# A change to a kernel

A Trainium2 kernel in raw Bass. Each change is traced through the code before it is run; then its result is given, and at the end why.

## The inputs

From the reference program:

~~~python
D_MODEL = 1024
BATCH = 1
SEQ = 1024
DEPTH = 1
CONV_DIM = D_MODEL
CONV_KERNEL = 31
POOL_DIM = D_MODEL
POOL_WINDOWS = (2, 4, 8, 16)
N_POOL_GROUPS = len(POOL_WINDOWS)
POOL_GROUP_DIM = POOL_DIM // N_POOL_GROUPS
POOL_OUT_GROUP_DIM = D_MODEL // N_POOL_GROUPS
D_FF = 2816
FFN_KERNEL = 3
IN_COLS = 2 * CONV_DIM + POOL_DIM + 2 * D_MODEL
EPS = 1e-6
kernel_name = "hybrid_gated_conformer_pool_block"
_drawn_inputs = setup_inputs
def setup_inputs(seed: int = 0) -> dict:
    key = jax.random.key(seed)
    ks = jax.random.split(key, 20)
    f32 = jnp.float32
    nrm = lambda k, shape: jax.random.normal(k, shape, f32)
    L, D = DEPTH, D_MODEL
    return {
        "x": nrm(ks[0], (BATCH, SEQ, D)),
        "w_in": nrm(ks[1], (L, D, IN_COLS)) * D ** -0.5,
        "b_in": nrm(ks[2], (L, IN_COLS)) * 0.02,
        "conv_dw_w": nrm(ks[3], (L, CONV_KERNEL, CONV_DIM)) * CONV_KERNEL ** -0.5,
        "conv_dw_b": nrm(ks[4], (L, CONV_DIM)) * 0.02,
        "conv_ln_g": 1.0 + 0.05 * nrm(ks[5], (L, CONV_DIM)),
        "conv_ln_b": 0.02 * nrm(ks[6], (L, CONV_DIM)),
        "conv_w_out": nrm(ks[7], (L, CONV_DIM, D)) * CONV_DIM ** -0.5,
        "pool_w": nrm(ks[8], (L, N_POOL_GROUPS, POOL_GROUP_DIM, POOL_OUT_GROUP_DIM)) * POOL_GROUP_DIM ** -0.5,
        "pool_scale": 1.0 + 0.05 * nrm(ks[9], (L, D)),
        "mix_w_out": nrm(ks[10], (L, D, D)) * D ** -0.5,
        "norm_mix": 1.0 + 0.05 * nrm(ks[11], (L, D)),
        "ffn_w_up": nrm(ks[12], (L, D, 2 * D_FF)) * D ** -0.5,
        "ffn_dw_w": nrm(ks[13], (L, FFN_KERNEL, 2 * D_FF)) * FFN_KERNEL ** -0.5,
        "ffn_dw_b": nrm(ks[14], (L, 2 * D_FF)) * 0.02,
        "ffn_w_down": nrm(ks[15], (L, D_FF, D)) * D_FF ** -0.5,
        "norm_ffn": 1.0 + 0.05 * nrm(ks[16], (L, D)),
        "norm_final": 1.0 + 0.05 * nrm(ks[17], (D,)),
    }
def setup_inputs(seed=0):
    import zlib
    import numpy as np
    out = dict(_drawn_inputs(seed))
    spreads = {}
    factors = {'b_in': 6.445,
     'conv_dw_b': 4.413,
     'conv_ln_g': 2.858,
     'conv_ln_b': 8.0,
     'ffn_dw_b': 4.066,
     'pool_scale': 3.492,
     'norm_ffn': 2.711}
    for name, (base, spread) in spreads.items():
        noise = np.random.default_rng([zlib.crc32(name.encode()), seed]).standard_normal(out[name].shape)
        drawn = base * np.exp(spread * noise) if base else spread * noise
        out[name] = __import__('jax').numpy.asarray(drawn.astype(out[name].dtype))
    for name, factor in factors.items():
        out[name] = (out[name] * factor).astype(out[name].dtype)
    return out
~~~

## The kernel

This version passes the check below. Parts that the changes do not touch are left out, as marked.

~~~python
EPS = 1e-6
P = 128
SEQ = 1024
HALF = SEQ // 2
PARTS = 4
PART = SEQ // PARTS
DM = 1024
KT = DM // P
TAPS = 31
PHASE = (TAPS + 1) // 2
PAD = PHASE - 1
WINDOWS = (2, 4, 8, 16)
NG = len(WINDOWS)
WPAD = max(WINDOWS)
D_FF = 2816
FT = D_FF // P
CH = 8 * P
PLAIN = 2
BLOCK = 4 * HALF
# ... lines 20 to 27 left out
START = tuple((x[0], int(x[1])) for x in (
# ... lines 29 to 33 left out
CHUNK, TURN = {}, {}
for _kind, _i in in_order():
    if _kind != "m":
        CHUNK[_kind, _i] = len(CHUNK)
    if _kind != "v":
        TURN[_kind, _i] = sum(2 if k == "m" else 1 for k, _ in TURN)
# ... lines 40 to 64 left out
def before_in_ring(n):
    d = n - FIRST_DOWN
    if d < EXTRA_AT:
        return n - RING + 1
# ... lines 69 to 80 stand in the diff
    f32, f32r = mybir.dt.float32, mybir.dt.float32r
# ... lines 82 to 87 stand in the diff
    with ctx:
        def sb(name, cols, dt=f32):
            return ctx.enter_context(nc.sbuf_tensor(name, [P, cols], dt))
        def two_views(name_f32, name_f32r, cols):
# ... lines 92 to 94 left out
        def sem(name):
            return ctx.enter_context(nc.semaphore(name))
        def sems(*names):
            return [sem(n) for n in names]
        TS = KT * SEQ
        h_hi, h_lo = sb("h_hi", TS, f32r), sb("h_lo", TS, f32r)
        res = sb("res", TS)
        cv, cv_r = two_views("cv", "cv_r", TS)
        ga, ga_r = two_views("ga", "ga_r", TS)
        raw = sb("raw", 2 * CH)
        w_hi, w_lo = sb("w_hi", 2 * CH, f32r), sb("w_lo", 2 * CH, f32r)
        GLW = 2 * (PAD + HALF)
        tmp = sb("tmp", 2 * GLW + 2 * SEQ + WPAD)
# ... lines 108 to 110 left out
        eps = sb("eps", 1)
        small = sb("small", 64)
        mean_w = sb("mean_w", P)
        ps = ctx.enter_context(nc.psum_tensor("ps", [P, 4 * SEQ], f32))
        def slot(n, a=0, b=SEQ):
            return ps[:, n * SEQ + a:n * SEQ + b]
        def bank(n, a=0, b=HALF):
            return ps[:, n * HALF + a:n * HALF + b]
        def tile(t, i, a=0, b=SEQ):
            return t[:, bass.ds(i * SEQ + a, b - a)]
        def span(h):
            return h * HALF, (h + 1) * HALF
        def part(p):
            return p * PART, (p + 1) * PART
        def par1(name, i):
            return par[:, bass.ds(i + _cols[name], 1)]
        csum = tmp[:, 2 * GLW:2 * GLW + SEQ]
        sgb = tmp[:, 2 * GLW + SEQ:2 * GLW + 2 * SEQ]
        def apart(t):
            return t.rearrange("p (m t) -> p t m", t=2)
        def planes(t):
            return t.rearrange("p (t m) -> p t m", t=2)
        def together(t):
            return t.rearrange("p (t m) -> p m t", t=2)
        def glu(c, odd, delay=0):
            return tmp[:, bass.ds((c % 2) * GLW + odd * (PAD + HALF) + PAD - delay, HALF)]
        def glu_planes(c):
            return planes(tmp[:, bass.ds((c % 2) * GLW, GLW)])[:, :, PAD:]
        def glu_both(c, delay=0):
            return cv[:, bass.ds(c * SEQ + PAD - delay, HALF)]
        sq = [tmp[:, i * GLW:i * GLW + SEQ] for i in range(2)]
# ... lines 142 to 159 left out
        def moving(h_t, m_t, name, k):
            if name[0] == "T":
                at = (int(name[1]) - 1) * BLOCK + k * HALF
# ... lines 163 to 178 left out
        def g_tile(h_t, m_t, f):
            i = f % G_SLOTS
            name, k = G_HOME[i // 2], 2 * (i % 2)
            if name[0] == "T":
                at = (int(name[1]) - 1) * BLOCK + k * HALF
                return m_t[:, at:at + SEQ].rearrange("p (k n) -> p k n", k=2)
# ... lines 185 to 194 stand in the diff
                return w_hi[:, n * CH:(n + 1) * CH], w_lo[:, n * CH:(n + 1) * CH]
            a = (n - 2) * 2 * CH
            return ga_r[:, a:a + CH], ga_r[:, a + CH:a + 2 * CH]
        nf_total = tmp[:, 2 * SEQ:3 * SEQ]
        nf_sq = [tmp[:, 3 * SEQ + i * HALF:3 * SEQ + (i + 1) * HALF] for i in range(2)]
        nf_diag = [tmp[:, a:b] for a, b in FINAL]
        nf_scale = tmp[:, SEQ:SEQ + PART]
        XW = WPAD + SEQ
        px = [cv[:, 6 * SEQ:6 * SEQ + XW], ga[:, 6 * SEQ:6 * SEQ + XW]]
        pst = [tmp[:, 2 * GLW + SEQ:2 * GLW + SEQ + XW], res[:, 6 * SEQ:6 * SEQ + XW]]
        pw_raw = res[:, 4 * SEQ:6 * SEQ]
        pp_hi = [ga_r[:, i * SEQ:(i + 1) * SEQ] for i in range(2)]
        pp_lo = [ga_r[:, (2 + i) * SEQ:(3 + i) * SEQ] for i in range(2)]
        GW = 4 * P
        pw_hi = [ga_r[:, (4 + i) * SEQ:(4 + i) * SEQ + GW] for i in range(2)]
# ... lines 210 to 239 stand in the diff
        t_sum, t_hi, t_lo = sems("t_sum", "t_hi", "t_lo")
        f_raw = [sem(f"f_raw{i}") for i in range(2)]
        f_sum, f_whi, f_wlo, f_used = sems("f_sum", "f_whi", "f_wlo", "f_used")
        f_v1, f_post = sems("f_v1", "f_post")
        f_acca, f_accb, f_ca1, f_ca, f_cb1, f_cb, f_gelu, f_g = sems(
            "f_acca", "f_accb", "f_ca1", "f_ca", "f_cb1", "f_cb", "f_gelu", "f_g")
        g_kept = [sem(f"g_kept{i}") for i in range(3)]
        g_back = [sem(f"g_back{i}") for i in range(2)]
# ... lines 248 to 254 stand in the diff
        def wait(eng, s, v):
            if not (isinstance(v, int) and v <= 0):
                eng.wait_ge(s, v)
        def out_of(turn):
            return 2 * turn + 2
# ... lines 260 to 282 stand in the diff
                for s in range(2):
                    sp.wait_ge(w_split, 2 * i + s - 1)
                    sp.dma_start(raw[:, s * CH:(s + 1) * CH],
                                 wstream[bass.ds((2 * i + s) * P, P), :]).then_inc(raw_loaded[s], 16)
            o_d = outT.rearrange("(k p) n -> p k n", p=P)
            def ffn_weights(b, dst, n):
                sp.wait_ge(f_wlo, n)
                sp.dma_start(dst, wffn[b * P:(b + 1) * P, :]).then_inc(f_raw[b % 2], 16)
            def keep_g(p):
                sp.wait_ge(f_g, p + 1)
                sp.dma_start(g_dram[p * P:(p + 1) * P, :], acc_b[p % 3]).then_inc(g_kept[p % 3], 16)
            def load_g(f):
                sp.wait_ge(g_kept[f % 3], 16 * (f // 3 + 1))
                if f >= 2:
                    sp.wait_ge(g_lo, f - 1)
                sp.dma_start(g_in[f % 2], g_dram[f * P:(f + 1) * P, :]).then_inc(g_back[f % 2], 16)
            sp.wait_ge(bc_done, n2[1]["nth"])
            sp.dma_start(raw_ffn[0], wffn[0:P, :]).then_inc(f_raw[0], 16)
            keep_g(0)
            sp.wait_ge(t_lo, 3)
            sp.dma_start(raw_ffn[1], wffn[P:2 * P, :]).then_inc(f_raw[1], 16)
# ... lines 304 to 306 left out
            first = FT - PLAIN
# ... lines 308 to 347 left out
            sp.wait_ge(out_stored, 16 * 9)
        @block.gpsimd
        def _(pool):
            pool.memset(mean_w[:, :], 1.0 / DM).then_inc(consts, 1)
            pool.memset(eps[:, :], EPS).then_inc(consts, 1)
# ... lines 353 to 357 left out
            def split(n, s, i):
                pool.wait_ge(raw_loaded[s], 16 * (i + 1))
                wait(pool, w_used, n - 3 if isinstance(n, int) and n < N_FIRST + 2 else n - 1)
                pool.sem_inc(split_go, 1)
                r, hi, lo = (t[:, s * CH:(s + 1) * CH] for t in (raw, w_hi, w_lo))
                pool.tensor_scalar(hi, r, 1.0, 0.0, ALU.mult, ALU.add).then_inc(w_hi_done, 1)
                pool.wait_ge(w_hi_done, n + 1)
                pool.tensor_tensor(lo, r, hi.bitcast(f32), ALU.subtract).then_inc(w_split, 1)
            def beside(what, i):
# ... lines 367 to 376 stand in the diff
                    pool.wait_ge(cv_done, i + 1)
                    wait(pool, cs_done, i)
                    pool.tensor_tensor(csum, csum, tile(cv, i), ALU.add).then_inc(cs_done, 1)
                if what == "gb":
                    pool.wait_ge(s1_out, out_of(TURN["b", i]))
                    pool.tensor_tensor(tile(res, i), sgb, tile(res, i), ALU.mult).then_inc(gb_done, 1)
                if what == "lo":
                    wait(pool, pool_mm, 2 * i)
                    for j in range(2):
                        pool.wait_ge(p_hi, 2 * i + j + 1)
                        pool.tensor_tensor(pp_lo[j], px[j][:, WPAD:], pp_hi[j].bitcast(f32), ALU.subtract).then_inc(p_lo, 1)
                if what == "w":
                    pool.wait_ge(pw_loaded, 16)
                    wait(pool, pool_mm, 2 * (i - 1))
                    r = pw_raw[:, i * GW:(i + 1) * GW]
                    pool.tensor_scalar(pw_hi[i % 2], r, 1.0, 0.0, ALU.mult, ALU.add).then_inc(pw_hi_done, 1)
# ... lines 393 to 399 stand in the diff
                pool.wait_ge(w_hi_done, n + 1)
                pool.tensor_tensor(lo, r, hi.bitcast(f32), ALU.subtract).then_inc(w_split, 1)
            def low_halves(z, a, b, bufs, ks=range(1, KT, 2)):
                for k in ks:
                    pool.wait_ge(z["hi"], k + 1)
# ... lines 405 to 412 stand in the diff
                for x in BESIDE.get(n, ()):
                    beside(x[:-1], int(x[-1]))
            def splits(i0, i1):
# ... lines 416 to 420 left out
            for n in range(FIRST_LOW, N_FFN):
                split(n, n % 2, n // 2)
                low_halves(n2[0], *span(0), None, (2 * (n - FIRST_LOW) + 1,))
            for n in range(N_FFN, N_FFN + 2):
                split(n, n % 2, n // 2)
            for n in range(N_FFN + 2, NCHUNKS):
                s = n % 2
                pool.wait_ge(raw_loaded[s], 16 * (n // 2 + 1))
                pool.wait_ge(w_used, N_FFN)
                hi, lo = up_kept(cv_r, s), up_kept(ga_r, s)
                pool.tensor_scalar(hi, raw[:, s * CH:(s + 1) * CH], 1.0, 0.0, ALU.mult, ALU.add).then_inc(w_hi_done, 1)
                pool.wait_ge(w_hi_done, n + 1)
                pool.tensor_tensor(lo, raw[:, s * CH:(s + 1) * CH], hi.bitcast(f32), ALU.subtract).then_inc(w_split, 1)
            low_halves(n2[1], *span(1), None)
            def w_low(n, src):
                pool.wait_ge(f_whi, n + 1)
                hi = ring_part(w_hi, h_hi, cv_r, ring_slot(n))
                lo = ring_part(w_lo, h_lo, ga_r, ring_slot(n))
# ... lines 439 to 441 left out
            for p in range(PLAIN, FT):
# ... lines 443 to 462 left out
                pool.tensor_tensor(w12, w_sum[1], w12, ALU.add).then_inc(f_sum, 1)
# ... lines 464 to 471 left out
            pool.wait_ge(nf[2]["sq"], 4)
            last = [tile(res, k, *FINAL[2]) for k in range(KT - BY_POOL, KT)]
            for j in range(BY_POOL):
                pool.tensor_scalar(last[j], last[j], par1("norm_final", KT - BY_POOL + j), None, ALU.mult).then_inc(last_gain, 1)
            pool.wait_ge(last_scale, 1)
            for j in range(BY_POOL):
                pool.wait_ge(last_gain, j + 1)
                pool.tensor_tensor(last[j], last[j], nf_scale, ALU.mult).then_inc(last_out, 1)
# ... lines 480 to 524 stand in the diff
            def read_out(turn, second, second_val, out_ap, func, **kw):
                for h in range(2):
                    act.wait_ge(*((s1_half, turn + 1) if h == 0 else (second, second_val)))
                    hold(turn)
# ... lines 529 to 545 stand in the diff
                                   ACT.Sigmoid, bias=par1("b_in", KT + c)).then_inc(s1_out, 1)
            def gate_a(c, turn, n):
                read_out(turn, w_used, n + 1, tile(ga, c), ACT.Sigmoid, bias=par1("b_in", 3 * KT + c))
            def gate_b(c, turn, n):
                wait(act, gb_done, c)
                if isinstance(c, int) and c == 0:
                    act.wait_ge(p_mean, 2 * NG)
                read_out(turn, w_used, n + 1, sgb, ACT.Sigmoid, bias=par1("b_in", 4 * KT + c))
            def pool_in(t, turn, n):
                wait(act, p_lo, 2 * (t // 2))
                read_out(turn, w_used, n + 1, px[t % 2][:, WPAD:], ACT.Identity, bias=par1("b_in", 2 * KT + t))
            def pool_hi(g):
                for j in range(2):
                    act.wait_ge(p_mean, 2 * g + j + 1)
                    wait(act, pool_mm, 2 * g)
                    act.activation(pp_hi[j], px[j][:, WPAD:], ACT.Copy).then_inc(p_hi, 1)
            def pool_out(g, turn):
                for m in range(2):
# ... lines 564 to 578 stand in the diff
                    value(i, CHUNK[kind, i])
                else:
                    handlers[kind](i, TURN[kind, i], CHUNK[kind, i])
                if (kind, i) in hi_after:
                    pool_hi(hi_after[kind, i])
# ... lines 584 to 588 left out
            def ln_squares(c0, c1):
                for c in range(c0, c1):
                    act.wait_ge(ln["d"], c + 1)
                    wait(act, ln["sum"], c - 1)
                    act.activation(sq[c % 2], tile(cv, c), ACT.Square).then_inc(ln["sq"], 1)
# ... lines 594 to 598 left out
            def ln_silu(c0, c1):
                for c in range(c0, c1):
                    act.wait_ge(ln["n"], c + 1)
# ... lines 602 to 608 left out
            act.activation(tile(ga, KT - 1), slot(0), ACT.Sigmoid, bias=par1("b_in", 4 * KT - 1)).then_inc(s1_out, 2)
# ... lines 610 to 636 left out
                act.activation(tile(h_hi, k, *span(h)), tile(res, k, *span(h)), ACT.Copy).then_inc(n2[h]["hi"], 1)
# ... lines 638 to 647 left out
            def t_high(name, n_sum, src):
# ... lines 649 to 651 left out
                at = int(name[1]) - 1
                act.activation(four(cv_r, 2 * at), src, ACT.Copy).then_inc(t_hi, 1)
            def first_a(p, need):
# ... lines 655 to 657 left out
                act.activation(acc_a[p % 3], slot(2 * (p % 2)), ACT.Identity, bias=par1("ffn_b", p),
                               scale=par1("ffn_w", p * 3 + 2)).then_inc(f_acca, 1)
            def first_b(p, need):
# ... lines 661 to 663 left out
                act.activation(acc_b[p % 3], slot(2 * (p % 2) + 1), ACT.Identity, bias=par1("ffn_b", p + FT),
                               scale=par1("ffn_w", (p + FT) * 3 + 2)).then_inc(f_accb, 1)
# ... lines 666 to 676 left out
            def pair_high(p, j):
# ... lines 678 to 680 left out
                at, sums = {P1: (0, 0), P6: (None, 2), P5: (None, 1), P7: (2, 3), P2: (1, 0), P4: (3, 0), P3: (1, 4)}[j]
# ... lines 682 to 762 left out
            for m in range(4):
                act.wait_ge(dn_ev, KT + m + 1)
                wait(act, half_sum, m - 1)
                act.activation(nf_total if m == 0 else tmp[:, 3 * SEQ:4 * SEQ], tile(res, m), ACT.Square).then_inc(half_sq, 1)
            act.wait_ge(half_sum, 3)
            for f in range(len(FINAL)):
                n = FINAL[f][1] - FINAL[f][0]
                for m in range(4):
                    t = 4 * f + m
                    act.wait_ge(x2_done, t + 1)
                    if t >= 2:
                        act.wait_ge(nf[(t - 2) // 4]["sum"], (t - 2) % 4 + 1)
                    act.activation(nf_sq[t % 2][:, 0:n], tile(res, 4 + m, *FINAL[f]), ACT.Square).then_inc(nf[f]["sq"], 1)
# ... lines 776 to 778 left out
            act.wait_ge(bc_done, nf[2]["nth"] + 1)
            act.activation(nf_scale, bank(1, 0, PART), ACT.Copy).then_inc(last_scale, 1)
        @block.vector
        def _(dve):
            n_inverted = [0]
            def invert(z, std, dst, n=HALF // P):
                dve.wait_ge(std_done, z["nth"])
                dve.reciprocal(small[:, std + n:std + 2 * n], small[:, std:std + n]).then_inc(inverted, 1)
                n_inverted[0] += 1
                dve.wait_ge(inverted, n_inverted[0])
# ... lines 789 to 855 stand in the diff
            both = both_w[:, :].rearrange("p (c t) -> p c t", c=KT)
# ... lines 857 to 867 stand in the diff
                for u in range(PHASE):
                    if u == at:
                        between()
                    back = PHASE - 1 - u
                    sums = [(acc_b, glu_both(c, back), both_w[:, bass.ds(c * PHASE + u, 1)]),
                            (acc_e, glu(c, 0, back), par1("conv_w", c * TAPS + 2 * u))]
                    if back:
                        sums.append((acc_o, glu(c, 1, back - 1), par1("conv_w", c * TAPS + 2 * u + 1)))
                    for acc, x, w in sums:
                        if u == 0:
                            dve.tensor_scalar(acc, x, w, None, ALU.mult).then_inc(conv_tap, 1)
                        else:
                            dve.wait_ge(conv_tap, base + n - 2)
                            out = x if acc is acc_o and back == 1 else acc
                            dve.scalar_tensor_tensor(out=out, in0=x, scalar=w, in1=acc, op0=ALU.mult,
                                                     op1=ALU.add).then_inc(conv_tap, 1)
                        n += 1
                even, odd = (cv[:, bass.ds(c * SEQ + i * HALF, HALF)] for i in range(2))
                bias = par1("conv_b", c)
                dve.wait_ge(conv_tap, base + n)
                dve.tensor_tensor(odd, acc_b, glu(c, 1), ALU.subtract).then_inc(conv_last, 1)
# ... lines 889 to 898 left out
            def pool_mean(g):
                w = WINDOWS[g]
                for j in range(2):
                    dve.wait_ge(s1_out, out_of(TURN["p", 2 * g + j]))
                    src, d, n = px[j], 1, 0
                    while d < w:
                        added(dve.tensor_tensor(pst[n][:, WPAD:], src[:, WPAD:], src[:, WPAD - d:WPAD - d + SEQ], ALU.add))
                        src, d, n = pst[n], 2 * d, 1 - n
# ... lines 907 to 979 left out
                                      tile(h_hi, k - 1, *span(h)).bitcast(f32), ALU.subtract).then_inc(z["lo_v"], 1)
# ... lines 981 to 1005 left out
            def t_low(name, n, src):
                dve.wait_ge(t_hi, n)
                at = 2 * (int(name[1]) - 1)
# ... lines 1009 to 1021 left out
            def gate(p):
                dve.wait_ge(f_gelu, p + 1)
                dve.wait_ge(f_cb, p + 1)
                dve.tensor_tensor(acc_b[p % 3], acc_a[p % 3], acc_b[p % 3], ALU.mult).then_inc(f_g, 1)
# ... lines 1026 to 1112 left out
                dve.tensor_tensor(nf_total[:, a:b], nf_total[:, a:b], nf_sq[(4 * f + m) % 2][:, 0:b - a], ALU.add).then_inc(nf[f]["sum"], 1)
# ... lines 1114 to 1134 left out
        def _(pe):
            def three(out, a_hi, a_lo, b_hi, b_lo, start, stop, onto=False):
                nc.tensor.matmul(out, a_hi, b_lo, start=start, stop=False, skip_group_check=onto)
                nc.tensor.matmul(out, a_lo, b_hi, start=False, stop=False, skip_group_check=onto)
                return nc.tensor.matmul(out, a_hi, b_hi, start=False, stop=stop, skip_group_check=onto)
# ... lines 1140 to 1171 left out
            def mean_of(dst, src, wait_for, done):
                pe.wait_ge(*wait_for)
                nc.tensor.matmul(dst, mean_w[:, :], src, start=True, stop=True).then_inc(done, 1)
# ... lines 1175 to 1182 left out
            def broadcast(z, dst, src):
                n = src.shape[-1]
                pe.wait_ge(diag_done, z["diags"] + n // P)
                for a in range(0, n, HALF):
                    b = min(a + HALF, n)
                    last = nc.tensor.matmul(dst[:, a:b], ones[:, :], src[:, a:b], start=True, stop=True)
                last.then_inc(bc_done, 1)
            def low_of(z, shared):
                if not shared:
# ... lines 1192 to 1252 stand in the diff
                for h in range(2):
                    wait(pe, s1_out, 2 * turn + h - 1)
                    last = half_tile(s, slot(1, *span(h)), h, h_hi, h_lo)
                    last.then_inc(w_used if h else s1_half, 1)
            def value(c, n, s):
                wait(pe, val_out, c)
                project(n, s, 0, h_hi, h_lo)
            def pool_map(g, turn):
                pe.wait_ge(pw_lo_done, g + 1)
                pe.wait_ge(p_lo, 2 * (g + 1))
                for m in range(2):
                    for h in range(2):
                        pe.wait_ge(s1_out, 2 * (turn + m) + h - 1)
# ... lines 1266 to 1270 left out
                        last.then_inc(pool_mm if h else s1_half, 1)
# ... lines 1272 to 1405 left out
            def down(d, f, m, out, a, b, first, last):
                h, n = a // HALF, b - a
                at = a - h * HALF
# ... lines 1409 to 1470 left out
def lay_out(np, x, w_in, b_in, conv_dw_w, conv_dw_b, conv_ln_g, conv_ln_b, conv_w_out, pool_w, pool_scale,
# ... lines 1472 to 1480 left out
    stream = np.ascontiguousarray(np.concatenate(chunks, axis=0))
# ... lines 1482 to 1484 left out
    ffn_stream = np.ascontiguousarray(np.concatenate(pairs, axis=0))
    def per_channel(v):
        return v.reshape(-1, P).T
    edge = np.zeros((NG, WPAD), np.float32)
    for g, w in enumerate(WINDOWS):
        edge[g] = w / np.minimum(np.arange(1, WPAD + 1), w)
    params = np.ascontiguousarray(np.concatenate([
        per_channel(norm_mix[0]), per_channel(b_in[0]),
        conv_dw_w[0].reshape(TAPS, KT, P).transpose(2, 1, 0).reshape(P, KT * TAPS),
        per_channel(conv_dw_b[0]), per_channel(conv_ln_g[0]), per_channel(conv_ln_b[0]), per_channel(pool_scale[0]),
        per_channel(norm_ffn[0]), per_channel(norm_final),
        ffn_dw_w[0].reshape(3, 2 * FT, P).transpose(2, 1, 0).reshape(P, 2 * FT * 3),
# ... lines 1497 to 1503 stand in the diff
    from concourse import mybir
    from concourse.bass_utils import run_bass_kernel_spmd
# ... lines 1506 to 1512 stand in the diff
    return np.ascontiguousarray(r.results[0]["outT"].T)[None]
~~~

## The check

Each version is built for the chip and then run in the instruction-level simulator with its race detector on. The run must end, and the outputs must be finite and agree with the reference within bounds. A version can fail by a data race, a semaphore race, a deadlock, NaN or inf, wrong values, a read of memory that it has not written, or a refusal by the build. The simulator fills memory that was never written with NaN and refuses most reads of bytes that still belong to an earlier tile.

## Change 1, to the kernel above

~~~diff
--- before.py
+++ after.py
@@ -69,12 +69,12 @@
     if d < EXTRA_AT + EXTRAS:
         return FIRST_DOWN + 2 * DKT
     return n - EXTRAS - RING + 1
-BESIDE = {2: ["glu0"], 4: ["w0", "w1"], 5: ["glu1"], 8: ["lo0", "cs0"], 9: ["glu2"], 12: ["lo1", "cs1", "w2"],
+BESIDE = {4: ["w0", "w1"], 5: ["glu1"], 8: ["lo0", "cs0"], 9: ["glu2"], 12: ["lo1", "cs1", "w2"],
           13: ["glu3"], 16: ["lo2", "cs2", "w3"], 17: ["glu4"], 20: ["cs3"], 21: ["lo3"], 22: ["glu5", "gb0"],
           23: ["gb1"], 25: ["glu6", "cs4"], 28: ["cs5"], 29: ["glu7"], 32: ["cs6"]}
 for _c in range(PAIR0, KT):
     BESIDE.setdefault(N_PAIRS + 2 * _c + 3, []).append(f"gb{_c}")
-def build(nc, xT, wstream, wffn, pool_w, params, outT):
+def build(nc, x, xT, wstream, wffn, pool_w, params, outT):
     import concourse.bass as bass
     from concourse import mybir
     from contextlib import ExitStack
@@ -82,6 +82,8 @@
     ACT = mybir.ActivationFunctionType
     ALU = mybir.AluOpType
     MEAN_AT = 5
+    FIRST = ((0, PART), (PART, HALF), (HALF, SEQ))
+    NF = len(FIRST)
     FINAL = ((0, HALF), (HALF, HALF + PART), (HALF + PART, SEQ))
     BY_POOL = 2
     ctx = ExitStack()
@@ -185,10 +187,10 @@
             row, col = int(name[1]) - 1, int(name[2]) - 1
             at = (4 * row + k) * SEQ
             return h_t[:, at:at + 2 * SEQ].rearrange("p (k n) -> p k n", k=2)[:, :, col * HALF:(col + 1) * HALF]
-        n1_sq = [t[:, i * KT * PART:(i + 1) * KT * PART] for t in (tmp, cv) for i in range(2)]
-        n1_diag = [cv[:, 4 * SEQ + h * HALF:4 * SEQ + (h + 1) * HALF] for h in range(2)]
-        n1_scale = [bank(6 + h) for h in range(2)]
-        scales_kept = cv[:, 5 * SEQ:5 * SEQ + HALF]
+        x_pos = cv
+        n1_diag = [ga[:, 4 * SEQ + a:4 * SEQ + b] for a, b in FIRST]
+        n1_scale = [slot(2, a, b) for a, b in FIRST]
+        POS_SUMS, POS_STD = 48, (0, 4, 8)
         N_FIRST = 4
         def first_w(n):
             if n < 2:
@@ -210,30 +212,30 @@
         pw_lo = [ga_r[:, (4 + i) * SEQ + GW:(4 + i) * SEQ + 2 * GW] for i in range(2)]
         gain_loaded, par_loaded, pw_loaded, out_stored = sems("gain_loaded", "par_loaded", "pw_loaded", "out_stored")
         xre_loaded = sem("xre_loaded")
-        x_loaded = [[sem(f"x_loaded{p}{q}") for q in range(2 if p == 0 else 1)] for p in range(PARTS)]
+        x_loaded = [{k: sem(f"x_loaded{p}{k}") for k in ((0,) if p == 1 else (0, 4))} for p in range(NF)]
+        pos_loaded = {k: sem(f"pos_loaded{k}") for k in (0, 1, 2, 4)}
         raw_loaded = [sem(f"raw_loaded{s}") for s in range(2)]
         split_go, w_hi_done, w_split, w_used = sems("split_go", "w_hi_done", "w_split", "w_used")
         consts, act_go, root_ready = sems("consts", "act_go", "root_ready")
-        inverted, gate_ready, scale_kept = sems("inverted", "gate_ready", "scale_kept")
+        inverted = sem("inverted")
         s1_half, s1_out, pool_mm = sems("s1_half", "s1_out", "pool_mm")
         var_done, std_done, diag_done, bc_done = sems("var_done", "std_done", "diag_done", "bc_done")
-        NORM_TILES = 2 * (HALF // P,) + (KT, HALF // P, HALF // P, HALF // P, PART // P, PART // P)
+        NORM_TILES = tuple((b - a) // P for a, b in FIRST) + (KT, HALF // P, HALF // P, HALF // P, PART // P, PART // P)
         def norm(i, names):
             return {"nth": i + 1, "diags": sum(NORM_TILES[:i])} | {n: sem(f"norm{i}_{n}") for n in names}
-        raw_hi, raw_lo, raw_used, scaled, squared, tree = sems(
-            "raw_hi", "raw_lo", "raw_used", "scaled", "squared", "tree")
-        n1 = [norm(1 - h, ("val", "hi", "lo_v", "lo_p")) for h in range(2)]
+        n1 = [norm(p, ("val", "hi", "lo_v", "lo_p")) for p in range(NF)]
+        pos_sum, third_half, val_half, first_glu = sems("pos_sum", "third_half", "val_half", "first_glu")
         pads, sums, pw_hi_done, pw_lo_done, p_mean, p_hi, p_lo = sems(
             "pads", "sums", "pw_hi_done", "pw_lo_done", "p_mean", "p_hi", "p_lo")
         gated = sem("gated")
         val_out, glu_done, conv_tap, conv_last, cv_done, cs_done, gb_done = sems(
             "val_out", "glu_done", "conv_tap", "conv_last", "cv_done", "cs_done", "gb_done")
-        ln = norm(2, ("mean", "d", "sq", "sum", "n", "z"))
+        ln = norm(NF, ("mean", "d", "sq", "sum", "n", "z"))
         h_used, z_hi, z_lo = sems("h_used", "z_hi", "z_lo")
         co_a, co_m, co_hi, co_lo = sems("co_a", "co_m", "co_hi", "co_lo")
         x1_done = sem("x1_done")
         n2_sq, n2_sum = sems("n2_sq", "n2_sum")
-        n2 = [norm(3 + h, ("val", "hi", "lo_v", "lo_p")) for h in range(2)]
+        n2 = [norm(NF + 1 + h, ("val", "hi", "lo_v", "lo_p")) for h in range(2)]
         x1_loaded = sem("x1_kept_most")
         x1_back = [sem(f"x1_back{i}") for i in range(2)]
         x1_last = sem("x1_kept_last")
@@ -248,7 +250,7 @@
         g_hi, g_lo, dn_mm, dn_ev = sems("g_hi", "g_lo", "dn_mm", "dn_ev")
         half_sq, half_sum = sems("half_sq", "half_sum")
         x2_mm, x2_done, last_gain, last_scale, last_out = sems("x2_mm", "x2_done", "last_gain", "last_scale", "last_out")
-        nf = [norm(5 + h, ("sq", "sum", "out")) for h in range(len(FINAL))]
+        nf = [norm(NF + 3 + h, ("sq", "sum", "out")) for h in range(len(FINAL))]
         x1_kept = nc.dram_tensor("x1_kept", (KT * P, SEQ), f32, kind="Internal").ap()
         g_dram = nc.dram_tensor("g_kept", (FT * P, SEQ), f32, kind="Internal").ap()
         block = ctx.enter_context(nc.Block())
@@ -260,23 +262,30 @@
         @block.sync
         def _(sp):
             x_s, x_d = res[:, :].rearrange("p (k n) -> p k n", k=KT), xT.rearrange("(k p) n -> p k n", p=P)
-            def load_x(p):
-                n, (a, b) = len(x_loaded[p]), part(p)
-                for q in range(n):
-                    k = slice(KT // n * q, KT // n * (q + 1))
-                    sp.dma_start(x_s[:, k, a:b], x_d[:, k, a:b]).then_inc(x_loaded[p][q], 16)
+            x_p = x.rearrange("(k p) n -> p k n", p=P)
+            def load_positions(k0, k1):
+                sp.dma_start(x_pos[:, k0 * SEQ:k1 * SEQ].rearrange("p (k n) -> p k n", k=k1 - k0),
+                             x_p[:, k0:k1, :]).then_inc(pos_loaded[k0], 16)
+            def load_x(p, k0, k1):
+                a, b = FIRST[p]
+                sp.dma_start(x_s[:, k0:k1, a:b], x_d[:, k0:k1, a:b]).then_inc(x_loaded[p][k0], 16)
             def load_weights(n):
                 s = n % 2
                 sp.dma_start(raw[:, s * CH:(s + 1) * CH], wstream[n * P:(n + 1) * P, :]).then_inc(raw_loaded[s], 16)
+            load_positions(0, 1)
+            load_positions(1, 2)
             load_weights(0)
-            load_x(0)
+            load_x(0, 0, 4)
+            load_x(0, 4, KT)
             load_weights(1)
-            load_x(1)
-            load_x(2)
+            load_positions(2, 4)
+            load_x(1, 0, KT)
             sp.wait_ge(w_split, 1)
             load_weights(2)
-            load_x(3)
             sp.dma_start(par[:, KT:], params[:, KT:]).then_inc(par_loaded, 16)
+            load_positions(4, KT)
+            load_x(2, 0, 4)
+            load_x(2, 4, KT)
             sp.wait_ge(w_split, 2)
             load_weights(3)
             with sp.Fori(2, NCHUNKS // 2) as i:
@@ -367,10 +376,8 @@
                 if what == "glu":
                     pool.wait_ge(val_out, i + 1)
                     pool.wait_ge(s1_out, out_of(TURN["g", i]))
-                    if i == 0:
-                            pool.wait_ge(pads, 5)
                     pool.tensor_tensor(glu_planes(i), glu_planes(i), planes(tile(cv, i)), ALU.mult).then_inc(gated, 1)
-                    pool.wait_ge(gated, i + 1)
+                    pool.wait_ge(gated, i)
                     pool.memset(cv[:, i * SEQ:i * SEQ + PAD], 0.0).then_inc(glu_done, 1)
                     pool.tensor_tensor(glu_both(i), glu(i, 0), glu(i, 1), ALU.add).then_inc(glu_done, 1)
                 if what == "cs":
@@ -393,7 +400,7 @@
                     pool.wait_ge(pw_hi_done, i + 1)
                     pool.tensor_tensor(pw_lo[i % 2], r, pw_hi[i % 2].bitcast(f32), ALU.subtract).then_inc(pw_lo_done, 1)
             LOOSE = max(BESIDE) // 2 + 1
-            for n in range(N_FIRST):
+            def split_first(n):
                 pool.wait_ge(raw_loaded[n % 2], 16 * (n // 2 + 1))
                 r, (hi, lo) = raw[:, n % 2 * CH:(n % 2 + 1) * CH], first_w(n)
                 pool.tensor_scalar(hi, r, 1.0, 0.0, ALU.mult, ALU.add).then_inc(w_hi_done, 1)
@@ -405,8 +412,10 @@
                     val = bufs[k % 4] if bufs else tile(res, k, a, b)
                     pool.tensor_tensor(tile(h_lo, k, a, b), val, tile(h_hi, k, a, b).bitcast(f32),
                                        ALU.subtract).then_inc(z["lo_p"], 1)
-            for h in (1, 0):
-                low_halves(n1[h], *span(h), None)
+            for n in range(N_FIRST - 1):
+                split_first(n)
+            low_halves(n1[2], *FIRST[2], None)
+            split_first(N_FIRST - 1)
             for n in range(2, 2 * LOOSE):
                 if n >= N_FIRST:
                     split(n, n % 2, n // 2)
@@ -480,45 +489,64 @@
         @block.scalar
         def _(act):
             def deviation(z, std, var, n=HALF // P):
-                act.wait_ge(var_done, z["nth"])
+                act.wait_ge(var_done, z["nth"] - NF)
                 act.activation(small[:, std:std + n], var[:, 0:n], ACT.Sqrt, bias=eps[:, :]).then_inc(std_done, 1)
             def root_table():
                 act.activation(small[:, 63:64], eps[:, :], ACT.Sqrt).then_inc(root_ready, 1)
-            def high_raw(p):
-                for k in range(KT):
-                    act.wait_ge(x_loaded[p][k * len(x_loaded[p]) // KT], 16)
-                    act.activation(tile(h_hi, k, *part(p)), tile(res, k, *part(p)), ACT.Copy,
-                                   scale=par1("norm_mix", k)).then_inc(raw_hi, 1)
-            def squares(p):
-                act.wait_ge(x_loaded[p][-1], 16)
-                for q in range(2):
-                    x = res[:, 4 * q * SEQ:4 * (q + 1) * SEQ].rearrange("p (k n) -> p k n", k=4)
-                    a, b = part(p)
-                    act.activation(n1_sq[p][:, 4 * q * PART:4 * (q + 1) * PART].rearrange("p (k n) -> p k n", k=4),
-                                   x[:, :, a:b], ACT.Square).then_inc(squared, 1)
-            def high1(h, k):
-                act.wait_ge(n1[h]["val"], k + 1)
-                act.activation(tile(h_hi, k, *span(h)), tile(res, k, *span(h)), ACT.Copy).then_inc(n1[h]["hi"], 1)
+            def square_sum(k):
+                act.wait_ge(pos_loaded[k if k < 2 else 2 if k < 4 else 4], 16)
+                x_k, at = x_pos[:, k * SEQ:(k + 1) * SEQ], POS_SUMS + k
+                act.activation(x_k, x_k, ACT.Square, accum_out=small[:, at:at + 1]).then_inc(pos_sum, 1)
+            def deviation1(p):
+                (a, b), std = FIRST[p], POS_STD[p]
+                act.wait_ge(pos_sum, b // P)
+                act.activation(small[:, std:std + (b - a) // P], small[:, POS_SUMS + a // P:POS_SUMS + b // P], ACT.Sqrt,
+                               bias=eps[:, :], scale=1.0 / DM).then_inc(std_done, 1)
+            def high1(p, k):
+                act.wait_ge(n1[p]["val"], k + 1)
+                act.activation(tile(h_hi, k, *FIRST[p]), tile(res, k, *FIRST[p]), ACT.Copy).then_inc(n1[p]["hi"], 1)
             act.dma_start(par[:, 0:KT], params[:, 0:KT]).then_inc(gain_loaded, 16)
             act.wait_ge(consts, 5)
             root_table()
-            act.wait_ge(gain_loaded, 16)
-            high_raw(0)
-            squares(0)
-            high_raw(1)
-            for p in (2, 3, 1):
-                squares(p)
-            deviation(n1[1], 0, n1_scale[1])
+            square_sum(0)
+            square_sum(1)
+            deviation1(0)
+            for k in range(KT):
+                high1(0, k)
+                if k in (5, 6):
+                    square_sum(k - 3)
+            deviation1(1)
             for k in range(KT):
                 high1(1, k)
-                if k == 4:
-                    deviation(n1[0], 8, n1_scale[0])
-            act.activation(small[:, 62:63], eps[:, :], ACT.Sigmoid).then_inc(gate_ready, 1)
-            act.wait_ge(bc_done, n1[0]["nth"])
-            act.activation(scales_kept, n1_scale[0], ACT.Copy).then_inc(scale_kept, 1)
-            act.wait_ge(raw_used, 1)
-            for k in range(KT // 2):
-                high1(0, k)
+            for k in range(4, KT):
+                square_sum(k)
+            deviation1(2)
+            def first_value(c, h):
+                out = planes(tmp[:, c * GLW:(c + 1) * GLW])[:, :, PAD + h * PART:PAD + (h + 1) * PART]
+                act.activation(out, apart(slot((0, 3)[c], *span(h))), ACT.Identity,
+                               bias=par1("b_in", c)).then_inc(val_out if h else val_half, 1)
+            def first_gate(h):
+                act.activation(planes(tile(cv, 0))[:, :, h * PART:(h + 1) * PART], apart(slot(1, *span(h))),
+                               ACT.Sigmoid, bias=par1("b_in", KT)).then_inc(s1_out, 1)
+            act.wait_ge(par_loaded, 16)
+            act.wait_ge(pads, 4)
+            act.wait_ge(s1_half, 1)
+            first_gate(0)
+            first_value(0, 0)
+            high1(2, 0)
+            high1(2, 1)
+            act.wait_ge(third_half, 1)
+            first_value(1, 0)
+            for k in range(2, KT):
+                high1(2, k)
+            act.wait_ge(w_used, 2)
+            first_gate(1)
+            first_value(0, 1)
+            act.wait_ge(n1[2]["lo_v"], KT // 2)
+            act.wait_ge(n1[2]["lo_p"], KT // 2)
+            act.dma_start(pw_raw, pool_w).then_inc(pw_loaded, 16)
+            act.wait_ge(w_used, 3)
+            first_value(1, 1)
             def hold(i):
                 if not isinstance(i, int):
                     act.sem_inc(act_go, 1)
@@ -529,17 +557,11 @@
                     act.activation(out_ap[:, h * HALF:(h + 1) * HALF], slot(1, *span(h)), func, **kw).then_inc(s1_out, 1)
             def value(c, n):
                 act.wait_ge(w_used, n + 1)
-                if c == 0:
-                    act.wait_ge(pads, 4)
-                if c < 2:
-                    act.wait_ge(scaled, 2 * c + 1)
                 wait(act, cv_done, c - 1)
-                act.activation(glu_planes(c), apart(slot(2 if c == 1 else 0)), ACT.Identity, bias=par1("b_in", c)).then_inc(val_out, 1)
+                act.activation(glu_planes(c), apart(slot(0)), ACT.Identity, bias=par1("b_in", c)).then_inc(val_out, 1)
             def gate(c, turn, n):
                 if c == 6:
                     act.wait_ge(p_lo, 2 * NG)
-                if c == 0:
-                    act.wait_ge(scaled, 2)
                 for h in range(2):
                     act.wait_ge(*((s1_half, turn + 1) if h == 0 else (w_used, n + 1)))
                     act.activation(planes(tile(cv, c))[:, :, h * PART:(h + 1) * PART], apart(slot(1, *span(h))),
@@ -564,15 +586,7 @@
                     read_out(turn + m, pool_mm, 2 * g + m + 1, tile(res, 2 * g + m), ACT.Copy, scale=par1("scale", 2 * g + m))
             handlers = {"g": gate, "a": gate_a, "b": gate_b, "p": pool_in}
             hi_after = {("p", 1): 0, ("m", 0): 1, ("m", 1): 2, ("m", 2): 3}
-            act.wait_ge(par_loaded, 16)
-            gate(0, TURN["g", 0], CHUNK["g", 0])
-            value(0, CHUNK["v", 0])
-            for k in range(KT // 2, KT):
-                high1(0, k)
-            act.wait_ge(n1[0]["lo_v"], KT // 2)
-            act.wait_ge(n1[0]["lo_p"], KT // 2)
-            act.dma_start(pw_raw, pool_w).then_inc(pw_loaded, 16)
-            for kind, i in START[2:]:
+            for kind, i in START[3:]:
                 if kind == "m":
                     pool_out(i, TURN[kind, i])
                 elif kind == "v":
@@ -789,67 +803,39 @@
                 for j in range(n):
                     dve.tensor_scalar(dst[:, j * P:(j + 1) * P], ident[:, :], small[:, std + n + j:std + n + j + 1], None,
                                       ALU.mult).then_inc(diag_done, 1)
-            def normed(h, at=None, between=None):
-                z = n1[h]
+            def normed(p, shared):
+                z, (a, b) = n1[p], FIRST[p]
+                def low(k):
+                    if not (shared and k % 2):
+                        dve.wait_ge(z["hi"], k + 1)
+                        dve.tensor_tensor(tile(h_lo, k, a, b), tile(res, k, a, b), tile(h_hi, k, a, b).bitcast(f32),
+                                          ALU.subtract).then_inc(z["lo_v"], 1)
                 dve.wait_ge(bc_done, z["nth"])
                 for k in range(KT):
-                    x = tile(res, k, *span(h))
-                    dve.scalar_tensor_tensor(out=x, in0=x, scalar=par1("norm_mix", k), in1=n1_scale[h],
+                    x_k = tile(res, k, a, b)
+                    if k in x_loaded[p]:
+                        dve.wait_ge(x_loaded[p][k], 16)
+                    dve.scalar_tensor_tensor(out=x_k, in0=x_k, scalar=par1("norm_mix", k), in1=n1_scale[p],
                                              op0=ALU.mult, op1=ALU.mult).then_inc(z["val"], 1)
-                    if k % 2:
-                        dve.wait_ge(z["hi"], k)
-                        dve.tensor_tensor(tile(h_lo, k - 1, *span(h)), tile(res, k - 1, *span(h)),
-                                          tile(h_hi, k - 1, *span(h)).bitcast(f32), ALU.subtract).then_inc(z["lo_v"], 1)
-                    if k == at:
-                        between()
+                    if k:
+                        low(k - 1)
+                low(KT - 1)
             def settled(z, shared):
                 dve.wait_ge(z["lo_v"], KT // 2 if shared else KT)
                 if shared:
                     dve.wait_ge(z["lo_p"], KT // 2)
             dve.wait_ge(consts, 5)
-            dve.wait_ge(gain_loaded, 16)
-            def low_raw(p):
-                for k in range(KT):
-                    dve.wait_ge(raw_hi, KT * p + k + 1)
-                    dve.scalar_tensor_tensor(out=tile(h_lo, k, *part(p)), in0=tile(res, k, *part(p)), scalar=par1("norm_mix", k),
-                                             in1=tile(h_hi, k, *part(p)).bitcast(f32), op0=ALU.mult,
-                                             op1=ALU.subtract).then_inc(raw_lo, 1)
-            def add_up(p, nth):
-                for i, n in enumerate((4, 2, 1)):
-                    if i:
-                        dve.wait_ge(tree, 3 * nth + i)
-                    else:
-                        dve.wait_ge(squared, 2 * nth + 2)
-                    x = n1_sq[p]
-                    dve.tensor_tensor(x[:, 0:n * PART], x[:, 0:n * PART], x[:, n * PART:2 * n * PART], ALU.add).then_inc(tree, 1)
-                    if i == 0:
-                        yield
-            low_raw(0)
-            list(add_up(0, 0))
-            low_raw(1)
-            list(add_up(2, 1))
-            list(add_up(3, 2))
-            rest = add_up(1, 3)
-            next(rest)
-            invert(n1[1], 0, n1_diag[1])
-            list(rest)
-            normed(1, 4, lambda: invert(n1[0], 8, n1_diag[0]))
-            dve.wait_ge(scale_kept, 1)
-            dve.wait_ge(raw_used, 1)
-            def scale(i):
-                dve.tensor_tensor(bank(2 * i), bank(2 * i), scales_kept, ALU.mult).then_inc(scaled, 1)
-            for i in range(2):
-                scale(i)
             for c in range(2):
                 for odd in range(2):
                     a = c * GLW + odd * (PAD + HALF)
                     dve.memset(tmp[:, a:a + PAD], 0.0).then_inc(pads, 1)
-            normed(0)
-            scale(2)
-            for h in range(2):
-                settled(n1[h], True)
+            dve.memset(csum, 0.0).then_inc(pads, 1)
+            dve.wait_ge(gain_loaded, 16)
+            for p in range(NF):
+                invert(n1[p], POS_STD[p], n1_diag[p], (FIRST[p][1] - FIRST[p][0]) // P)
+                normed(p, p == NF - 1)
+            settled(n1[NF - 1], True)
             dve.wait_ge(par_loaded, 16)
-            dve.memset(csum, 0.0).then_inc(pads, 1)
             for t in px + pst:
                 dve.memset(t[:, 0:WPAD], 0.0).then_inc(pads, 1)
             taps_w = par[:, _cols["conv_w"]:_cols["conv_w"] + KT * TAPS].rearrange("p (c t) -> p c t", c=KT)
@@ -857,11 +843,19 @@
             dve.tensor_copy(both[:, :, 0:1], taps_w[:, :, 0:1]).then_inc(pads, 1)
             dve.tensor_tensor(both[:, :, 1:], taps_w[:, :, 1::2], taps_w[:, :, 2::2], ALU.add).then_inc(pads, 1)
             dve.wait_ge(pads, 11)
+            dve.wait_ge(val_out, 1)
+            dve.wait_ge(s1_out, 2)
+            dve.tensor_tensor(glu_planes(0), glu_planes(0), planes(tile(cv, 0)), ALU.mult).then_inc(first_glu, 1)
+            dve.wait_ge(first_glu, 1)
+            dve.memset(cv[:, 0:PAD], 0.0).then_inc(first_glu, 1)
+            dve.tensor_tensor(glu_both(0), glu(0, 0), glu(0, 1), ALU.add).then_inc(first_glu, 1)
+            dve.wait_ge(val_half, 2)
             def conv(c, between=(), at=None):
                 base = c * (3 * PHASE - 1)
                 if isinstance(c, int) and c == 0:
-                    dve.wait_ge(val_out, 2)
-                dve.wait_ge(glu_done, 2 * c + 2)
+                    dve.wait_ge(first_glu, 3)
+                else:
+                    dve.wait_ge(glu_done, 2 * c)
                 wait(dve, cv_done, c)
                 acc_b, acc_e, acc_o = bank(4), bank(5), bank(6)
                 n = 0
@@ -1192,61 +1186,55 @@
                     return lambda k: (z["lo_v"], k + 1)
                 return lambda k: (z["lo_p"] if k % 2 else z["lo_v"], k // 2 + 1)
             pe.wait_ge(consts, 5)
-            def variance1(h):
-                pe.wait_ge(tree, 12 - 3 * h)
-                for j in range(HALF // P):
-                    src = n1_sq[2 * h + j // 2][:, j % 2 * P:(j % 2 + 1) * P]
-                    last = nc.tensor.matmul(n1_scale[h][:, j:j + 1], src, mean_w[:, 0:1], start=True, stop=True)
-                last.then_inc(var_done, 1)
-            def broadcast1(h):
-                broadcast(n1[h], n1_scale[h], n1_diag[h])
+            def broadcast1(p):
+                broadcast(n1[p], n1_scale[p], n1_diag[p])
             def keep_busy(n):
                 for _ in range(n):
                     nc.tensor.matmul(bank(0, 0, P), ones[:, :], ident[:, :], start=True, stop=True)
-            def first(n, k, out, a, b):
+            def first(n, k, dst, a, b):
                 hi, lo = first_w(n)
-                return three(out, hi[:, k * P:(k + 1) * P], lo[:, k * P:(k + 1) * P], tile(h_hi, k, a, b), tile(h_lo, k, a, b),
-                             k == 0, k == KT - 1)
-            def low1(h, k):
-                z = n1[h]
-                pe.wait_ge(z["lo_p"] if k % 2 else z["lo_v"], k // 2 + 1)
-            keep_busy(16)
-            for p in range(2):
+                return three(slot(dst, a, b), hi[:, k * P:(k + 1) * P], lo[:, k * P:(k + 1) * P], tile(h_hi, k, a, b),
+                             tile(h_lo, k, a, b), k == 0, k == KT - 1)
+            keep_busy(18)
+            broadcast1(0)
+            keep_busy(6)
+            pe.wait_ge(w_split, 1)
+            LATE = 4
+            for k in range(KT + LATE):
+                if k < KT:
+                    pe.wait_ge(n1[0]["lo_v"], k + 1)
+                    first(0, k, 0, *FIRST[0])
+                if k == LATE:
+                    pe.wait_ge(w_split, 2)
+                if k >= LATE:
+                    first(1, k - LATE, 1, *FIRST[0])
+            broadcast1(1)
+            for k in range(KT):
+                pe.wait_ge(n1[1]["lo_v"], k + 1)
                 for n in range(2):
-                    pe.wait_ge(w_split, n + 1)
-                    for k in range(KT):
-                        pe.wait_ge(raw_lo, KT * p + k + 1)
-                        last = first(n, k, slot(n, *part(p)), *part(p))
+                    last = first(n, k, n, *FIRST[1])
             last.then_inc(s1_half, 1)
             pe.wait_ge(w_split, 3)
             for k in range(KT):
-                if k == 3:
-                    variance1(1)
-                if k == 7:
-                    broadcast1(1)
-                last = first(2, k, slot(2, *span(0)), *span(0))
-            last.then_inc(raw_used, 1)
+                if k == 4:
+                    broadcast1(2)
+                last = first(2, k, 3, *span(0))
+            last.then_inc(third_half, 1)
             for k in range(KT):
-                if k == 2:
-                    variance1(0)
-                if k == 6:
-                    broadcast1(0)
-                low1(1, k)
+                pe.wait_ge(*low_of(n1[2], True)(k))
                 for n in range(2):
-                    last = first(n, k, slot(n, *span(1)), *span(1))
+                    last = first(n, k, n, *span(1))
                     if k == KT - 1:
                         last.then_inc(w_used, 1)
             for k in range(KT):
-                last = first(2, k, slot(2, *span(1)), *span(1))
+                last = first(2, k, 3, *span(1))
             last.then_inc(w_used, 1)
             turn = TURN["g", 1]
             pe.wait_ge(w_split, N_FIRST)
             for h in range(2):
                 pe.wait_ge(s1_out, 2 * turn + h - 1)
                 for k in range(KT):
-                    if h == 0:
-                        low1(0, k)
-                    last = first(N_FIRST - 1, k, slot(1, *span(h)), *span(h))
+                    last = first(N_FIRST - 1, k, 1, *span(h))
                 last.then_inc(w_used if h else s1_half, 1)
             def through_slot1(kind_n, s, turn):
                 pe.wait_ge(w_split, kind_n + 1)
@@ -1497,7 +1485,7 @@
         per_channel(ffn_dw_b[0]), np.broadcast_to(edge.reshape(1, -1), (P, NG * WPAD)),
     ], axis=1))
     pw = np.ascontiguousarray(pool_w[0].reshape(NG, 2, P, 2, P).transpose(2, 0, 1, 3, 4).reshape(P, 2 * CH))
-    return {"xT": np.ascontiguousarray(x[0].T), "wstream": stream, "wffn": ffn_stream, "pool_w": pw, "params": params}
+    return {"x": np.ascontiguousarray(x[0]), "xT": np.ascontiguousarray(x[0].T), "wstream": stream, "wffn": ffn_stream, "pool_w": pw, "params": params}
 def kernel(**inputs):
     import numpy as np
     import concourse.bacc as bacc
@@ -1506,7 +1494,7 @@
     arrays = lay_out(np, **{k: np.asarray(v) for k, v in inputs.items()})
     nc = bacc.Bacc("TRN2", target_bir_lowering=False, num_devices=1)
     args = [nc.dram_tensor(f"in_{n}", arrays[n].shape, mybir.dt.float32, kind="ExternalInput").ap()
-            for n in ("xT", "wstream", "wffn", "pool_w", "params")]
+            for n in ("x", "xT", "wstream", "wffn", "pool_w", "params")]
     out = nc.dram_tensor("outT", (DM, SEQ), mybir.dt.float32, kind="ExternalOutput").ap()
     build(nc, *args, out)
     r = run_bass_kernel_spmd(nc, [{f"in_{n}": a for n, a in arrays.items()}], core_ids=[0])
~~~

### Trace

1. Hunks in order.
- `BESIDE` loses `glu0`; `build` gains `x`.
- `FIRST` gives three column ranges: 0-256, 256-512, 512-1024.
- `x_pos` is cv; `n1_diag` moves to ga 4096-5120; `n1_scale` moves to slot 2 (banks 4, 5); sums sit in small 48-55.
- Semaphores: `n1` has three norms, `pos_loaded`, `pos_sum`, `third_half`, `val_half` and `first_glu` are new, and the later norms shift by one.
- SP reorders its loads. Pool's `gated` wait changes, and `split_first(3)` moves behind `low_halves`.
- ACT gets position sums, `first_value` and `first_gate`, and its loop starts at `START[3:]`.
- DVE gets a new `normed`, `pads` order and first glu. PE gets a new first sequence, with chunk 2 in slot 3.
- The host passes x.

2. Norm numbering. `NORM_TILES` is (2,2,4,8,4,4,4,2,2). The three first norms have diags 0, 2, 4 and nth 1, 2, 3. `ln` has diags 8, as before, and nth 4; `n2` has nth 5, 6; `nf` has 7, 8, 9, so index 8 exists. Three `broadcast1` calls give bc_done 3 and three `deviation1` calls give std_done 3, so both shift by one. `var_done` loses its two early increments, and `z["nth"] - NF` gives 1 for `ln`, where it was 3 after two early ones. The printed counts agree.

3. Position sums. x rows `(k p)` put position 128k+p on partition p, and `accum_out` fills small column 48+k. `deviation1` waits pos_sum 2, 4, 8 before reading columns 48-49, 50-51, 52-55. Waits on `pos_loaded` use keys 0, 1, 2, 4, which all exist and are each loaded once. Std columns: p=0 takes 0-1 with reciprocals 2-3, p=1 takes 4-7, p=2 takes 8-15. Nothing overlaps 48-55, 62 or 63. The sum over 1024 features with scale 1/1024 and eps gives the RMS. The ScalarE accumulator is read only behind a semaphore.

4. Does cv as `x_pos` meet a later writer too early? `first_gate(0)` writes cv tile 0 on ACT, after ACT itself waited pos_sum 8. DVE's memset of `px[0]` (cv 6144-6159) follows `invert(n1[2])`, which waits std_done 3, issued after pos_sum 8. Both are ordered.

5. ga. `first_w(2)` and `first_w(3)` take 0-2047 and 2048-4095; the diagonals start at 4096. `pw_hi[0]` overlaps the diagonals, but `w0` waits `pw_loaded`, whose DMA follows `n1[2]["lo_v"]` 4, which follows bc_done 3. PE has finished reading the diagonals by then.

6. PSUM banks 4 and 5. Scales for p=0 and p=1 share bank 4. Could `broadcast1(1)` write bank 4 while DVE reads p=0's scale? It needs diag_done 4, made by `invert(n1[1])`, behind `low(7)` of p=0, which waits hi 8, which waits val 8. All eight scale reads are complete. `broadcast1(2)` writes bank 5 while bank 4 is being read: a different bank.

7. Accumulation groups. Chunk 0 uses bank 0 and chunk 1 bank 2. FIRST[1]'s start clears bits of bank 0 or 2 only after FIRST[0]'s group ended. The `LATE` loop runs k=0..11: chunk 0 for 0-7, chunk 1 for 4-11. Chunk 2 goes to bank 6 and later bank 7, with a broadcast to bank 5 between. No open group is cleared.

8. ACT reads against PE writes. After s1_half 1, `first_gate(0)` reads bank 2 and `first_value(0,0)` bank 0, while PE writes 6, then 1 and 3. `first_value(1,0)` reads bank 6 after `third_half` while PE goes to 1, 3, 7. `first_gate(1)` and `first_value(0,1)` read 3 and 1 after w_used 2; PE is then in 7, and next in bank 2 after s1_out 1 and bank 3 after s1_out 2. `first_value(1,1)` reads 7 after w_used 3.

9. Conv uses banks 4, 5, 6. Bank 6 was chunk 2's first half, read by `first_value(1,0)`. `dve.wait_ge(val_half, 2)` precedes conv, and only that read makes the count 2. Bank 7 is not a conv accumulator. The removed `val_out` 2 wait is thus replaced for the bank that conv still shares.

10. First glu on DVE. Waits: `val_out` 1 (after `first_value(0,1)`, itself behind `(0,0)` on the FIFO ScalarE) and `s1_out` 2. The product increments first_glu to 1 and is waited; the memset of cv 0-14 and the sum to cv 15-526 are disjoint; conv 0 waits 3. Is pool's count right? glu1 makes gated 1 and waits `i` = 1; glu4 waits 4, glu7 waits 7. glu_done after glu c is 2c, and conv c waits 2c. The mult is therefore still ordered before the memset and the add.

11. Removed `pads` 5 wait. It guarded csum and tmp. csum is next used by `cs0`, which waits cv_done 1, behind DVE's `pads` 11. The count is 4+1+4+2 = 11. ACT waits pads 4 before its tmp writes. The squares that once filled tmp are gone.

12. res reuse. `low(k-1)` reads DVE's own product only after hi k, which proves val k. `pst[1]`'s memset and the `pw_raw` DMA both wait lo_v 4 and lo_p 4 of the third norm, which cover DVE, ACT and pool reads. `x_loaded` keys (0,4), (0), (0,4) match the loads.

13. Cycle hunt. ACT reaches `deviation1(2)` without needing chunk 2. PE needs w_split 3: pool does splits 0-2 before `low_halves`, and SP loads chunk 2 at w_split 1. `broadcast1(2)` at k=4 lets DVE produce vals; ACT does high1(2,0), (2,1) and waits `third_half`, which needs nothing from the third norm beyond that broadcast. Pool's `low_halves` waits hi 2 and up, supplied later. `split_first(3)` is needed only after w_used 3. No cycle appears.

14. Chunk order. `START` is not printed; PE puts chunk 2 in the bank that `first_value(1, ·)` reads and chunk 3 is `g1`, so `START[3:]` fits. w_used reaches 2, 3, 4 and s1_half 1, 2 as before. split(4) waits w_used 1, split(5) waits 2.

15. Operands: DVE takes one PSUM input per op, slices of 256 match between `apart` and `planes`, pool touches SBUF only. No fault was found. The riskiest new access is conv's accumulator in bank 6 against ACT's read of chunk 2, closed by `dve.wait_ge(val_half, 2)`. The forecast is a pass; the residue is hidden lines that might use an old name.

Verdict before the run: it passes the check (chance of passing: 82 in 100).

### Result

The version passed the check. It also gave the right result on a Trainium2 chip.

## Why change 1 passed

A near version failed with a semaphore race:

~~~text
SemaphoreRace: Pool (I-349) increments semaphore 154:gated from 1 to 2 and is not ordered after DVE (I-2850)'s wait for it >= 1, which can be met by DVE (I-2848) (incremented it to 1) and also by this update: on hardware the wait may pass after either.
~~~

From that version to this one:

~~~diff
--- before.py
+++ after.py
@@ -225,5 +225,5 @@
             return {"nth": i + 1, "diags": sum(NORM_TILES[:i])} | {n: sem(f"norm{i}_{n}") for n in names}
         n1 = [norm(p, ("val", "hi", "lo_v", "lo_p")) for p in range(NF)]
-        pos_sum, gate_ready, third_half, val_half = sems("pos_sum", "gate_ready", "third_half", "val_half")
+        pos_sum, third_half, val_half, first_glu = sems("pos_sum", "third_half", "val_half", "first_glu")
         pads, sums, pw_hi_done, pw_lo_done, p_mean, p_hi, p_lo = sems(
             "pads", "sums", "pw_hi_done", "pw_lo_done", "p_mean", "p_hi", "p_lo")
@@ -378,5 +378,5 @@
                     pool.wait_ge(s1_out, out_of(TURN["g", i]))
                     pool.tensor_tensor(glu_planes(i), glu_planes(i), planes(tile(cv, i)), ALU.mult).then_inc(gated, 1)
-                    pool.wait_ge(gated, i + 1)
+                    pool.wait_ge(gated, i)
                     pool.memset(cv[:, i * SEQ:i * SEQ + PAD], 0.0).then_inc(glu_done, 1)
                     pool.tensor_tensor(glu_both(i), glu(i, 0), glu(i, 1), ALU.add).then_inc(glu_done, 1)
@@ -846,12 +846,15 @@
             dve.wait_ge(val_out, 1)
             dve.wait_ge(s1_out, 2)
-            dve.tensor_tensor(glu_planes(0), glu_planes(0), planes(tile(cv, 0)), ALU.mult).then_inc(gated, 1)
-            dve.wait_ge(gated, 1)
-            dve.memset(cv[:, 0:PAD], 0.0).then_inc(glu_done, 1)
-            dve.tensor_tensor(glu_both(0), glu(0, 0), glu(0, 1), ALU.add).then_inc(glu_done, 1)
+            dve.tensor_tensor(glu_planes(0), glu_planes(0), planes(tile(cv, 0)), ALU.mult).then_inc(first_glu, 1)
+            dve.wait_ge(first_glu, 1)
+            dve.memset(cv[:, 0:PAD], 0.0).then_inc(first_glu, 1)
+            dve.tensor_tensor(glu_both(0), glu(0, 0), glu(0, 1), ALU.add).then_inc(first_glu, 1)
             dve.wait_ge(val_half, 2)
             def conv(c, between=(), at=None):
                 base = c * (3 * PHASE - 1)
-                dve.wait_ge(glu_done, 2 * c + 2)
+                if isinstance(c, int) and c == 0:
+                    dve.wait_ge(first_glu, 3)
+                else:
+                    dve.wait_ge(glu_done, 2 * c)
                 wait(dve, cv_done, c)
                 acc_b, acc_e, acc_o = bank(4), bank(5), bank(6)
~~~

The place most easily broken is the handover of the first GLU tile from Pool to DVE. DVE now does tile 0 and Pool still does tiles 1 to 7, so a semaphore that both engines increment can let one engine's update satisfy the other's wait.

The line that keeps it right is `planes(tile(cv, 0)), ALU.mult).then_inc(first_glu, 1)`, followed by `dve.wait_ge(first_glu, 1)`. In the printed code only DVE increments and waits on `first_glu`. That leaves `gated` to Pool, where tile i's product raises it to i and `pool.wait_ge(gated, i)` follows.

In the near version DVE (I-2848) raised `gated` to 1 and waited for 1 (I-2850). Pool's tile 1 product (I-349) took it from 1 to 2. Pool first waits on `val_out` and `s1_out`, both raised by ACT, and neither follows DVE's wait or the increment that the wait counted, so Pool's update is ordered after neither.

The rule behind the message: an update that can also meet a wait must be ordered after it or after the increments that it counted. `glu_done` had two incrementing engines too, a likely second race that the message does not name. The passing version has Pool alone raise it, with `dve.wait_ge(glu_done, 2 * c)`, while conv 0 waits `first_glu` 3.

The trace in hindsight. The forecast was right. Step 10 decided it: it recounts `first_glu` to 3, `gated` to i and `glu_done` to 2c, and all three hold. It checked values and order only; it did not ask which engines increment each semaphore, the very risk that the near version met. Step 15 named bank 6 as riskiest; `dve.wait_ge(val_half, 2)` does close that. Step 6 errs in one detail: `broadcast1(2)` waits `diag_done` 8, made behind `low(7)` of p=1, so the reads of bank 4 are already over when it writes bank 5; its conclusion stands. Recounted: `pads` 4+1+4+2 = 11, `NORM_TILES` (2,2,4,8,4,4,4,2,2), `diag_done` 4 for the second broadcast, PE's `s1_out` waits 1 and 2. Step 14 rested on the unprinted `START`; the pass, in the simulator and on the chip, settles that doubt.

To carry over. When one iteration of a loop's work moves to another engine, list for each semaphore it used every engine that increments it and every wait on it. Give the moved work its own semaphore unless the other engine's increment is ordered after the wait or after the increments that the wait counts, and recount the thresholds left behind.
